# A change to a kernel

A Trainium2 kernel in raw Bass. Each change is traced through the code before it is run; then its result is given, and at the end why.

## The inputs

From the reference program:

~~~python
D_MODEL = 1024
BATCH = 1
SEQ = 256
DEPTH = 1
DEC_BATCH = 8
DEC_SEQ = 8
PAST_LEN = 2048
PAGE_SIZE = 128
GLA_HEADS = 4
GLA_DK = D_MODEL // 8
GLA_DV = D_MODEL // 4
GLA_KEY = GLA_HEADS * GLA_DK
GLA_VAL = GLA_HEADS * GLA_DV
GATE_RANK = 16
GATE_NORMALIZER = 16.0
GLA_CHUNK = 64
RMS_EPS = 1e-6
POOL_GROUPS = 4
POOL_WIDTH = D_MODEL // 2
POOL_GC = POOL_WIDTH // POOL_GROUPS
POOL_WINDOWS = (2, 4, 8, 16)
POOL_WMAX = 16
POOL_BUF = POOL_WMAX - 1
N_EXPERTS = 32
TOP_K = 4
D_FF = D_MODEL
SWIGLU_LIMIT = 7.0
GLU_ALPHA = 1.702
MOE_BLOCK = 128
LN_EPS = 1e-5
DEEPNORM_ALPHA = (2.0 * DEPTH) ** 0.25
DEEPNORM_BETA = (8.0 * DEPTH) ** -0.25
IN_SIZES = (GLA_KEY, GLA_KEY, GLA_VAL, GATE_RANK, GLA_VAL, POOL_WIDTH, D_MODEL, D_MODEL)
N_IN = sum(IN_SIZES)
kernel_name = 'gla_pool_gated_moe_deepnorm_step'
~~~

The reference program's inputs, by name, type and shape:

~~~text
x_prompt: float32 [1, 256, 1024]
x_sample: float32 [8, 8, 1024]
state_gla: float32 [1, 8, 4, 128, 256]
state_pool: float32 [1, 8, 15, 512]
w_in: float32 [1, 1024, 5648]
w_gk2: float32 [1, 16, 512]
b_gk: float32 [1, 512]
gla_norm_w: float32 [1, 256]
w_branch_gla: float32 [1, 1024, 1024]
w_pool_grp: float32 [1, 4, 128, 128]
pool_scale: float32 [1, 512]
w_branch_pool: float32 [1, 512, 1024]
b_gates: float32 [1, 2048]
w_out: float32 [1, 1024, 1024]
ln1_g: float32 [1, 1024]
ln1_b: float32 [1, 1024]
w_router: float32 [1, 1024, 32]
b_router: float32 [1, 32]
w_gu: float32 [1, 32, 1024, 2048]
b_gu: float32 [1, 32, 2048]
w_down: float32 [1, 32, 1024, 1024]
b_down: float32 [1, 32, 1024]
ln2_g: float32 [1, 1024]
ln2_b: float32 [1, 1024]
~~~

## The kernel

This version passes the check below. Parts that the changes do not touch are left out, as marked.

~~~python
from contextlib import ExitStack
import concourse.bass as bass
from concourse import mybir
D = 1024
KC = D // 128
NP, B, L = 256, 8, 8
NS = B * L
NT = NP + NS
HEADS, DK, DV = 4, 128, 256
C = 64
PBUF = 15
WMAX = 16
# ... lines 13 to 28 left out
MIX_UNITS = ([("k", i) for i in range(2)] + [("q", i) for i in range(2)] + [("v", i) for i in range(4)]
             + [(kind, i) for i in range(4) for kind in ("g", "ga")]
             + [("u", i) for i in range(2)] + [("ba", i) for i in range(4)] + [("gb", i) for i in range(4)]
             + [("bb", i) for i in range(2)]
# ... lines 33 to 35 left out
NMIX = len(MIX_UNITS)
UP_UNITS, DOWN_UNITS = KC, KC // 2
EXP_UNITS = UP_UNITS + DOWN_UNITS
COL0 = {"q": 0, "k": 512, "v": 1024, "lr": 2048, "g": 2064, "u": 3088, "ga": 3600, "gb": 4624}
PRODUCTS = ([("xt", i) for i in range(KC)] + [("k", i) for i in range(4)] + [("lr",), ("cols",)] + [("q", 0)]
            + [("gk", i) for i in range(4)] + [("q", i) for i in range(1, 4)] + [("bgt",)]
# ... lines 42 to 52 stand in the diff
            + [("rk",), ("cnt",), ("gwt",)])
NO = {p: n for n, p in enumerate(PRODUCTS)}
LAST_USE = [len(range(i, len(PRODUCTS), 8)) for i in range(8)]
def unit_at(n):
    if n < UP_UNITS:
        return True, 0, n
# ... lines 59 to 65 left out
NCST = 0
for _name, _n in (("ident", 128), ("ones", 128), ("pmask", 128), ("smask", 64), ("upto", 128),
                  ("iota64", 64), ("iota32", 32), ("bmask", B), ("rcnt", 64)):
    CST[_name] = (NCST, _n)
    NCST += _n
def constants():
    import numpy as np
    c = np.zeros((128, NCST), np.float32)
# ... lines 74 to 78 left out
    put("ident", p[:, None] == i)
    put("ones", 1.0)
    put("pmask", (p[:, None] // C == i // C) & (p[:, None] <= i))
    j = np.arange(64)
    put("smask", (p[:, None] // L == j // L) & (p[:, None] <= j))
# ... lines 84 to 86 left out
    put("bmask", p[:, None] // L == np.arange(B))
# ... lines 88 to 90 left out
    starts[:, :, 0:NP:C] = 0.0
    starts[:, :, NP:NT:L] = 0.0
# ... lines 93 to 96 left out
XT = 0
QR = 2560
KR = 3840
# ... lines 100 to 102 left out
BB = 7680
# ... lines 104 to 106 left out
KLT = 13312
OT = 14848
WRT = GA2 + 640
SP = 17408
SS = 19456
G = 21504
SO = 24064
RMS = SO + 2048
CONST = 26624
BGU = CONST + NCST
# ... lines 117 to 120 left out
ARENA = MISC + 64
# ... lines 122 to 145 left out
def build(nc, x_p, x_s, state_gla, state_pool, w_in, w_gk2, b_gk, gla_norm_w, w_bgla, w_grp, pool_scale,
          w_bpool, b_gates, w_out, ln1_g, ln1_b, w_router, b_router, w_gu, b_gu, w_down, b_down, ln2_g, ln2_b,
          c_cols, c_starts, c_lists, y_p, y_s, ngp, npp, ngs, nps):
# ... lines 149 to 154 left out
    with ExitStack() as ctx:
        def sem(name):
            return ctx.enter_context(nc.semaphore(name))
        f32r = mybir.dt.float32r
        with nc.sbuf_tensor("arena_r", [128, ARENA], f32r) as ar_r, \
                nc.sbuf_tensor("ring_r", [128, MORE_AT, UNIT], f32r) as ring_r:
            pass
        ar = ctx.enter_context(nc.sbuf_tensor("arena", [128, ARENA], f32))
# ... lines 163 to 166 left out
        ps = [ctx.enter_context(nc.psum_tensor(f"bank{i}", [128, 512], f32)) for i in range(8)]
        def reg(at, n, *dims, p=128, p0=0):
            v = ar[p0:p0 + p, at:at + n]
            if len(dims) == 1:
                v = v.rearrange("p (a b) -> p a b", a=dims[0])
            if len(dims) == 2:
                v = v.rearrange("p (a b c) -> p a b c", a=dims[0], b=dims[1])
            return v
        def cst(name, p=128, n=None):
            at, full = CST[name]
            return ar[0:p, CONST + at:CONST + at + (n or full)]
        ident = cst("ident")
        def reg_r(at, n, dim):
            return ar_r[:, at:at + n].rearrange("p (a b) -> p a b", a=dim)
        xt = (reg_r(XT, KC * NT, KC),
# ... lines 182 to 188 stand in the diff
        ke = reg(KE, HEADS * NT, HEADS)
        bb = reg(BB, HEADS * NT, HEADS)
        ee = reg(EE, HEADS * NT, HEADS)
        xr = reg(VR, 3 * D, 3)
        v = xr
        klt = reg(KLT, 3 * 512, 3)
# ... lines 195 to 201 left out
        sp_st = reg(SP, 2 * 4 * DV, 2, 4)
        ss_st = [reg(SS, B * DV, B), reg(SO, B * DV, B)]
        gs = reg(G, 8 * NT, 8)
        ga = [reg(QE + (2 + i) * NT, NT) if i < 6 else reg(GA2 + (i - 6) * NT, NT) for i in range(8)]
        gb = reg(OT, 8 * NT, 8)
        klm = reg(KR, B * DK, B, p=NS)
        po = reg(KR, 4 * NT, 4)
        up_pad = reg(BB, 4 * (PBUF + NP), 4)
        us_pad = reg(KLT, 4 * B * (PBUF + L), 4, B)
        spb = reg(SP, 512, p=B * PBUF)
        wgrp = reg(SP + 512, 512, 4)
        wrt = reg(WRT, 256, KC)
        pool_out_p = ar[0:PBUF, SP + 1024:SP + 1536]
        pool_out_s = ar[0:NS, SS:SS + 512]
        ln1 = (reg(KR, D), reg(BB, D))
        ln2 = (reg(LN2, D), reg(LN2 + D, D))
        wlr = reg(KE, KC * 16, KC)
        wgk2 = ar[0:16, KE + 128:KE + 640]
        lrt = ar[0:16, KE + 640:KE + 960]
        rows = ar[0:26, KE + 960:KE + 1088]
        bgu_rows = ar[0:NE, G:G + 2048]
        bdn_rows = ar[0:NE, BDR:BDR + D]
        gwt = ar[0:NE, GWT:GWT + NT]
        bgu = reg(BGU, 512, 16)
# ... lines 226 to 230 left out
        xgt = reg(XGT, 1024, KC)
        onehot = reg(OH, 3 * 128, 3)
        onehot_w = reg(OHW, 3 * 128, 3)
        actt = reg(ACTT, 512, KC)
        g1 = reg(G1, 512, KC)
        u1 = reg(U1, 512, KC)
        sg = reg(SG, 512, KC)
# ... lines 238 to 247 left out
        lists = ar[0:1, LISTS:LISTS + 2 * NID]
        found = ar[0:1, LISTS + 2 * NID:LISTS + 4 * NID]
# ... lines 250 to 256 left out
        sm = reg(MISC + 30, 3 * TOPK, 3)
        rsum = reg(MISC + 42, 3)
        top24 = ar[0:1, LISTS + 4 * NID:LISTS + 4 * NID + RANKS]
        low = ar[0:1, LISTS + 4 * NID + RANKS:LISTS + 4 * NID + 2 * RANKS]
        filled = [sem(f"slot{i}_filled") for i in range(SLOTS)]
        bank_full = [sem(f"bank{i}_full") for i in range(8)]
        bank_free = [sem(f"bank{i}_free") for i in range(8)]
        x_in = sem("x_in")
        cst_in = sem("cst_in")
        small_in = sem("small_in")
        bgu_in = sem("bgu_in")
        starts_in = sem("starts_in")
        ss_in = [sem(f"ss_in{i}") for i in range(HEADS)]
        x_again = sem("x_again")
        late_in = sem("late_in")
        ln1_in = sem("ln1_in")
# ... lines 273 to 278 left out
        xt_ready = sem("xt_ready")
# ... lines 280 to 294 left out
        v_ready = sem("v_ready")
        sig_ready = sem("sig_ready")
        g_ready = sem("g_ready")
        at_ready = sem("at_ready")
        klt_ready = sem("klt_ready")
# ... lines 300 to 307 left out
        u_ready = sem("u_ready")
        pb_ready = sem("pb_ready")
        po_ready = sem("po_ready")
        pg_ready = sem("pg_ready")
        pool_out_ready = sem("pool_out_ready")
        gb_ready = sem("gb_ready")
# ... lines 314 to 347 left out
        def full(name):
            n = NO[name]
            return bank_full[n % 8], n // 8 + 1
        def freed(name):
            return bank_free[NO[name] % 8]
        def bank(name):
            return ps[NO[name] % 8]
# ... lines 355 to 360 left out
        for kind, i in MIX_UNITS:
# ... lines 362 to 365 left out
            elif kind == "bb":
# ... lines 367 to 370 left out
        for n, (kind, i) in enumerate(MIX_UNITS[:NSPLIT - 2]):
            for half in range(2):
                if kind == "v":
                    p = ("v", i, 2)
                elif MIX_UNITS[n + 2][0] == "bb":
# ... lines 376 to 379 left out
        def parts(n):
            chunks = 4 if MIX_UNITS[n][0] == "bb" else KC
# ... lines 382 to 388 left out
        FREE_AFTER = ([None] * MORE + [("gb", 7)] * 2 + [LAST[u] for u in MIX_UNITS[-8:-4]] + [LAST[("bb", 1)]] * 2
# ... lines 390 to 403 left out
        def by_chunk(view, t):
            if t == 0:
                return view[:, :, 0:NP].rearrange("p h (c i) -> p h c i", i=C)
            return view[:, :, NP:NT].rearrange("p h (c i) -> p h c i", i=L)
        block = ctx.enter_context(nc.Block())
        @block.sync
        def _(sp):
# ... lines 411 to 419 stand in the diff
                    at = 0
                    for vec, count in ((b_gates, 16), (b_gk, 4), (gla_norm_w, 2), (pool_scale, 4)):
                        sp.dma_start(rows[at:at + count, :], vec[0, :].rearrange("(c p) -> c p", p=128)).then_inc(small_in, 16)
                        at += count
                if n >= RING:
                    sp.wait_ge(*full(LAST[MIX_UNITS[n - RING]]))
                dst = ring[:, n % RING, :]
                if kind in COL0:
                    src = w_in[0, :, COL0[kind] + 256 * i:COL0[kind] + 256 * (i + 1)]
                    sp.dma_start(dst.rearrange("p (c n) -> p c n", c=KC),
                                 src.rearrange("(c p) n -> p c n", p=128)).then_inc(filled[n % RING], 16)
                elif kind == "bb":
                    src = w_bpool[0, :, 512 * i:512 * (i + 1)]
                    sp.dma_start(dst.rearrange("p (c n) -> p c n", c=4),
                                 src.rearrange("(c p) n -> p c n", p=128)).then_inc(filled[n % RING], 16)
                else:
                    w = w_bgla if kind == "ba" else w_out
                    src = w[0, :, 256 * i:256 * (i + 1)]
                    sp.dma_start(dst.rearrange("p (c n) -> p c n", c=KC),
                                 src.rearrange("(c p) n -> p c n", p=128)).then_inc(filled[n % RING], 16)
            def load_unit(is_up, e, j, pos):
                s = POSITIONS[pos]
                dst = slot_view(pos)
                if is_up:
                    src = w_gu[0, ds(e, 1), j * 128:(j + 1) * 128, :].rearrange("e p n -> p (e n)")
                    sp.dma_start(dst, src).then_inc(filled[s], 16)
                else:
                    src = w_down[0, ds(e, 1), j * 256:(j + 1) * 256, :].rearrange("e (c p) n -> p (e c) n", p=128)
                    sp.dma_start(dst.rearrange("p (c n) -> p c n", c=2), src).then_inc(filled[s], 16)
            def next_unit(n, m=None):
# ... lines 450 to 453 left out
                sp.wait_ge(up_used if was_up else down_used, count)
                is_up, e, j = unit_at(n)
                load_unit(is_up, e if m is None else m * PERIOD + e, j, n % SLOTS)
            sp.wait_ge(stored_s, 16 * HEADS)
            sp.wait_ge(stored_p, 16 * HEADS)
            sp.wait_ge(po_ready, 5)
            sp.wait_ge(stored, 16 * 2)
            sp.wait_ge(late_in, 16 * (3 + B))
            for n in range(SLOTS):
                if n >= MORE:
                    sp.wait_ge(*full(FREE_AFTER[n]))
# ... lines 465 to 468 left out
            with sp.Fori(0, (NE - 3) // PERIOD) as loop:
                m = sp.snap(loop)
# ... lines 471 to 474 left out
            sp.wait_ge(lists_ready, 1)
            count = sp.value_load(n_later[0:1, 0:1], min_val=0, max_val=RANKS)
            with sp.If(count > 0):
                with sp.Fori(0, count) as b:
                    e = sp.value_load(later[0:1, 1, ds(b, 1)], min_val=0, max_val=NE - 1)
                    sp.wait_ge(down_used, b * DOWN_UNITS + NE * DOWN_UNITS)
                    for j in range(EXP_UNITS):
                        load_unit(j < UP_UNITS, e, j if j < UP_UNITS else j - UP_UNITS, j)
            for t, (t0, n) in enumerate(TILES):
                sp.wait_ge(y_final, 2 * t + 2)
                dst = y_p[0, t0:t0 + n, :] if t < 2 else y_s.rearrange("b s d -> (b s) d")
                sp.dma_start(dst, y[0:n, t, :]).then_inc(y_stored, 16)
            sp.wait_ge(y_stored, 16 * 3)
            sp.wait_ge(stored_s, 16 * 4)
# ... lines 489 to 494 stand in the diff
            def load_states(h):
                pool.dma_start(ss_st[h % 2], state_gla[0, :, h, :, :].rearrange("b d v -> d b v"))\
                    .then_inc(ss_in[h], 16)
            load_states(0)
            load_states(1)
# ... lines 500 to 512 left out
            pool.dma_start(nps[0, :, 0:PBUF - L, :], state_pool[0, :, L:PBUF, :]).then_inc(stored, 16)
            pool.wait_ge(pool_out_ready, 2)
            pool.dma_start(npp[0, 0, :, :], pool_out_p).then_inc(stored, 16)
            for b in range(B):
                pool.dma_start(nps[0, b, PBUF - L:PBUF, :], pool_out_s[b * L:(b + 1) * L, :]).then_inc(late_in, 16)
            pool.wait_ge(late_in, 16 * (3 + B))
            pool.wait_ge(*full(("ba", 7)))
            for t, (t0, n) in enumerate(TILES):
                src = x_p[0, t0:t0 + n, :] if t < 2 else x_s.rearrange("b s d -> (b s) d")
                pool.dma_start(xr[0:n, t, :], src).then_inc(x_again, 16)
# ... lines 523 to 528 stand in the diff
            pool.dma_start(ln2[0], ln2_g[0:1, :].broadcast_to([128, D])).then_inc(ln2_in, 16)
            pool.dma_start(ln2[1], ln2_b[0:1, :].broadcast_to([128, D])).then_inc(ln2_in, 16)
            pool.wait_ge(stored, 16 * 2)
        @block.tensor
        def _(pe):
            mm = nc.tensor.matmul
            def claim(name):
                n = NO[name]
                if n >= 8:
                    pe.wait_ge(bank_free[n % 8], n // 8)
                return ps[n % 8]
# ... lines 540 to 542 left out
            def weights_times(kind, i, rhs, chunks=KC, per_unit=2, between=None):
                n = UNIT_NO[(kind, i // per_unit)]
                w = parts(n)[1:]
                split(n, (i % per_unit) * 2 // per_unit)
                o = claim((kind, i))
                f0 = (i % per_unit) * 128
                for c in range(chunks):
                    if between is not None:
                        between(c)
                    for a, b in THREE:
                        last = mm(o[:, 0:NT], w[a][:, c, f0:f0 + 128], rhs[b][:, c, :],
                                  start=c == 0 and a + b == 0, stop=c == chunks - 1 and a == 1)
                last.then_inc(full((kind, i))[0], 1)
            pe.wait_ge(cst_in, 16)
            pe.wait_ge(x_in, 48)
            for c in range(KC):
                o = claim(("xt", c))
# ... lines 560 to 569 stand in the diff
                for a, b in THREE:
                    last = mm(o[:, 0:NT], wlr_parts[a][:, c, :], xt[b][:, c, :],
                              start=c == 0 and a + b == 0, stop=c == KC - 1 and a == 1)
            last.then_inc(full(("lr",))[0], 1)
            o = claim(("cols",))
            nc.tensor.transpose(o[:, 0:26], rows, ident[0:26, 0:26]).then_inc(full(("cols",))[0], 1)
            weights_times("q", 0, xt)
            pe.wait_ge(lr_ready, 1)
            for i in range(4):
                o = claim(("gk", i))
                mm(o[:, 0:NT], wgk2[:, i * 128:(i + 1) * 128], lrt, start=True, stop=True)\
                    .then_inc(full(("gk", i))[0], 1)
            for i in range(1, 4):
                weights_times("q", i, xt)
            pe.wait_ge(bgu_in, 16)
            o = claim(("bgt",))
            for c in range(16):
                last = nc.tensor.transpose(o[:, c * NE:(c + 1) * NE], bgu_rows[:, c * 128:(c + 1) * 128],
                                           ident[0:NE, 0:NE])
            last.then_inc(full(("bgt",))[0], 1)
            def tokens_times(kind, j, t, acts):
                w = unit(kind, j).rearrange("p (c n) -> p c n", c=KC)
                t0 = TILES[t][0]
                o = claim((kind, j, t))
                for c in range(KC):
                    last = mm(o[:, 0:256], acts[c][:, t0:t0 + 128], w[:, c, :], start=c == 0, stop=c == KC - 1)
                last.then_inc(full((kind, j, t))[0], 1)
            def samples_times(kind, s, acts, counted=None):
                name = (kind + "s", s)
                o = claim(name)
                for c in range(KC):
                    if counted is not None:
                        pe.wait_ge(counted, c + 1)
                    for side in range(2):
                        w = unit(kind, 2 * s + side).rearrange("p (c n) -> p c n", c=KC)
                        last = mm(o[side * NS:(side + 1) * NS, 0:256], acts[c][:, NP:NT], w[:, c, :],
                                  start=c == 0, stop=c == KC - 1)
                last.then_inc(full(name)[0], 1)
            for j in range(4):
# ... lines 609 to 611 left out
                for t in range(3):
                    t0 = (0, 128, NT - 128)[t]
                    o = claim(("v", j, t))
                    for c in range(KC):
                        for a, b in THREE:
                            last = mm(o[:, 0:256], xt[a][:, c, t0:t0 + 128], w[b][:, c, :],
                                      start=c == 0 and a + b == 0, stop=c == KC - 1 and a == 1)
                    last.then_inc(full(("v", j, t))[0], 1)
            pe.wait_ge(qk_ready, 4)
            for t, (t0, n) in enumerate(TILES):
                o = claim(("a", t))
                for h in range(HEADS):
                    last = mm(o[0:n, h * n:(h + 1) * n], ke[:, h, t0:t0 + n], qe[:, h, t0:t0 + n], start=True, stop=True)
                last.then_inc(full(("a", t))[0], 1)
            for t, (t0, n) in enumerate(TILES):
                o = claim(("kt", t))
# ... lines 628 to 644 stand in the diff
                    def one(b):
                        s0 = NP + b * L
                        mm(outs[vc][:, s0:s0 + L], ss_st[h % 2][:, b, vc * 128:(vc + 1) * 128],
# ... lines 648 to 654 stand in the diff
                    f0 = h * DV + vc * 128
                    for t, (t0, n) in enumerate(TILES):
                        mm(o[:, t0:t0 + n], v[0:n, t, f0:f0 + 128], at_[0:n, t, h * n:(h + 1) * n],
                           start=False, stop=False, skip_group_check=True)
                    for c in range(1, NP // C):
                        last = mm(o[:, c * C:(c + 1) * C], sp_st[:, h % 2, c - 1, vc * 128:(vc + 1) * 128],
                                  q[:, h, c * C:(c + 1) * C], start=False, stop=c == NP // C - 1,
# ... lines 662 to 664 left out
                for i in range(4):
                    o = claim(("kvs", h, i))
                    for half in range(2):
                        last = mm(o[:, half * DV:(half + 1) * DV], klm[:, 2 * i + half, :],
                                  v[0:NS, 2, h * DV:(h + 1) * DV], start=True, stop=True)
                    last.then_inc(full(("kvs", h, i))[0], 1)
                weights_times("ga", 2 * h, xt)
                weights_times("ga", 2 * h + 1, xt)
                pe.wait_ge(sq_ready, 2 * h + 2)
                o = claim(("rms", h))
                for vc in range(2):
                    last = mm(o[:, 0:NT], cst("ones"), sq[:, vc, :], start=vc == 0, stop=vc == 1)
                last.then_inc(full(("rms", h))[0], 1)
            for i in range(4):
                weights_times("u", i, xt)
            pe.wait_ge(o_split, 2)
            for i in range(8):
                weights_times("ba", i, o_parts)
            pe.wait_ge(late_in, 48)
            o = claim(("pb",))
            for g in range(4):
                last = nc.tensor.transpose(o[:, g * 120:(g + 1) * 120], spb[:, g * 128:(g + 1) * 128],
                                           ident[0:120, 0:120])
            last.then_inc(full(("pb",))[0], 1)
            pe.wait_ge(u_ready, 4)
            o = claim(("up",))
            for g in range(4):
                last = nc.tensor.transpose(o[0:PBUF, g * 128:(g + 1) * 128], up_pad[:, g, NP:NP + PBUF], ident)
            last.then_inc(full(("up",))[0], 1)
            pe.wait_ge(po_ready, 1)
            o = claim(("us",))
# ... lines 696 to 707 stand in the diff
            def turn_h(t, h_count, ht_count):
                t0, n = TILES[t]
                for half in range(2):
                    pe.wait_ge(h_ready, h_count + half)
                    o = claim(("ht", t, half))
                    for c in range(4):
                        f0 = (4 * half + c) * 128
                        last = nc.tensor.transpose(o[:, c * n:(c + 1) * n], hrow[0:n, t, f0:f0 + 128], ident[0:n, 0:n])
                    last.then_inc(full(("ht", t, half))[0], 1)
                o = claim(("lg", t))
                pe.wait_ge(ht_ready, ht_count)
                for c in range(KC):
                    last = mm(o[0:n, 0:NE], ot[:, c, t0:t0 + n], wrt[:, c, :], start=c == 0, stop=c == KC - 1)
# ... lines 721 to 733 left out
            o = claim(("rk",))
            for t, (t0, n) in enumerate(TILES):
                for s in range(t):
                    mm(o[:, t * NE:(t + 1) * NE], cst("ones"), msk[:, s, :], start=s == 0, stop=False)
                last = mm(o[:, t * NE:(t + 1) * NE], cst("upto", p=n), msk[0:n, t, :], start=t == 0, stop=True)
            last.then_inc(full(("rk",))[0], 1)
            o = claim(("cnt",))
            for t, (t0, n) in enumerate(TILES):
                last = mm(o[0:1, 0:NE], cst("ones", p=n, n=1), msk[0:n, t, :], start=t == 0, stop=t == 2)
            last.then_inc(full(("cnt",))[0], 1)
            def gather(pair_count):
                pe.wait_ge(onehot_ready, pair_count)
                for c in range(KC):
                    for t, (t0, n) in enumerate(TILES):
                        last = mm(ps[6 + c // 4][:, (c % 4) * 128:(c % 4 + 1) * 128], hrow[0:n, t, c * 128:(c + 1) * 128],
                                  onehot[0:n, t, :], start=t == 0, stop=t == 2)
                last.then_inc(gathered, 1)
            def turn_slots(pair_count):
                pe.wait_ge(onehot_w_ready, pair_count)
                for t, (t0, n) in enumerate(TILES):
                    last = nc.tensor.transpose(ps[5][:, t0:t0 + n], onehot_w[0:n, t, :], ident[0:n, 0:n])
# ... lines 755 to 862 left out
        def _(act):
# ... lines 864 to 877 left out
            for c in range(KC):
                act.wait_ge(*full(("xt", c)))
                A(xt[0][:, c, :], bank(("xt", c))[:, 0:NT], ACT.Copy).then_inc(xt_high, 1)
# ... lines 881 to 884 left out
            A(wlr_parts[0].rearrange("p c (r n) -> p c r n", n=16), wlr.unsqueeze(2).broadcast_to([128, KC, 8, 16]), ACT.Copy)                .then_inc(wlr_high, 1)
            high_part(1, 0)
            high_part(1, 1)
            for i in range(4):
                act.wait_ge(*full(("k", i)))
                A(k[:, i, :], bank(("k", i))[:, 0:NT], ACT.Copy).then_inc(freed(("k", i)), 1)
                high_after(("k", i))
            act.wait_ge(*full(("lr",)))
            A(lrt, bank(("lr",))[0:16, 0:NT], ACT.Copy).then_inc(lr_ready, 1)
            act.wait_ge(lr_ready, 1)
            act.sem_inc(freed(("lr",)), 1)
# ... lines 896 to 900 left out
            act.sem_inc(qk_in, 1)
# ... lines 902 to 904 left out
            act.wait_ge(xt_ready, KC)
# ... lines 906 to 913 left out
            A(qe[:, :, :], bb[:, :, :], ACT.Exp, scale=1.0 / 16).then_inc(exp_ready, 1)
            A(ke[:, :, :], bb[:, :, :], ACT.Exp, scale=-1.0 / 16).then_inc(exp_ready, 1)
# ... lines 916 to 919 left out
            for t, (t0, n) in enumerate(TILES):
                act.wait_ge(*full(("kt", t)))
                A(klt[0:n, t, :], bank(("kt", t))[0:n, :], ACT.Copy).then_inc(klt_ready, 1)
            act.wait_ge(klt_ready, 3)
            for t in range(3):
                act.sem_inc(freed(("kt", t)), 1)
            for name in PRODUCTS[NO[("v", 0, 0)]:NO[("v", 3, 2)] + 1]:
                act.wait_ge(freed(name), NO[name] // 8 + 1)
            act.sem_inc(v_ready, 1)
            for h in range(HEADS):
                for i in (2 * h, 2 * h + 1):
                    act.wait_ge(*full(("g", i)))
                    A(gs[:, i, :], bank(("g", i))[:, 0:NT], ACT.Sigmoid).then_inc(sig_ready, 1)
# ... lines 933 to 935 left out
                for vc in range(2):
                    act.wait_ge(*full(("o", h, vc)))
                    A(sq[:, vc, :], bank(("o", h, vc))[:, 0:NT], ACT.Square).then_inc(sq_ready, 1)
                    A(ot[:, 2 * h + vc, :], bank(("o", h, vc))[:, 0:NT], ACT.Copy).then_inc(freed(("o", h, vc)), 1)
                for i in (2 * h, 2 * h + 1):
                    act.wait_ge(*full(("ga", i)))
                    A(ga[i], bank(("ga", i))[:, 0:NT], ACT.Sigmoid, bias=cols[:, i:i + 1])\
# ... lines 943 to 947 left out
                A(rms, bank(("rms", h))[:, 0:NT], ACT.Sqrt, bias=eps_rms, scale=1.0 / DV)\
                    .then_inc(freed(("rms", h)), 1)
            act.wait_ge(freed(("ga", 7)), NO[("ga", 7)] // 8 + 1)
            act.sem_inc(ga_ready, 1)
# ... lines 952 to 955 left out
            for i in range(4):
                act.wait_ge(*full(("u", i)))
                A(up_pad[:, i, PBUF:], bank(("u", i))[:, 0:NP], ACT.Copy)
                A(us_pad[:, i, :, PBUF:], bank(("u", i))[:, NP:NT].rearrange("p (b s) -> p b s", s=L), ACT.Copy)\
                    .then_inc(u_ready, 1)
                high_after(("u", i))
            act.wait_ge(u_ready, 4)
            for i in range(4):
                act.sem_inc(freed(("u", i)), 1)
            for i in range(8):
                high_after(("ba", i))
            for name, dst, n in ((("up",), pool_out_p, PBUF), (("us",), pool_out_s, NS)):
                act.wait_ge(*full(name))
                A(dst, bank(name)[0:n, :], ACT.Copy).then_inc(pool_out_ready, 1)
# ... lines 970 to 985 stand in the diff
                    act.wait_ge(*full(("ht", t, half)))
                    A(ot[:, 4 * half:4 * half + 4, t0:t0 + n],
                      bank(("ht", t, half))[:, 0:4 * n].rearrange("p (c n) -> p c n", n=n), ACT.Copy)\
                        .then_inc(ht_ready, 1)
            for i, t in enumerate(ORDER):
# ... lines 991 to 995 left out
                for half in range(2):
                    act.sem_inc(freed(("ht", t, half)), 1)
# ... lines 998 to 1052 left out
        def _(dve):
# ... lines 1054 to 1064 left out
            def low_after(p):
                for n, half in AFTER.get(p, ()):
                    low_part(n, half)
            V.memset(eps_rms, RMS_EPS)
            V.memset(eps_ln, LN_EPS)
            for c in range(KC):
                dve.wait_ge(*full(("xt", c)))
                dve.wait_ge(xt_high, c + 1)
                V.tensor_tensor(xt[1][:, c, :], bank(("xt", c))[:, 0:NT], xt[0][:, c, :], ALU.subtract)\
                    .then_inc(xt_ready, 1)
# ... lines 1075 to 1078 left out
            V.tensor_tensor(wlr_parts[1].rearrange("p c (r n) -> p c r n", n=16),
                            wlr.unsqueeze(2).broadcast_to([128, KC, 8, 16]),
                            wlr_parts[0].rearrange("p c (r n) -> p c r n", n=16), ALU.subtract).then_inc(wlr_ready, 1)
            dve.wait_ge(xt_ready, KC)
            for c in range(KC):
                dve.sem_inc(freed(("xt", c)), 1)
            low_part(1, 0)
            low_part(1, 1)
            for i in range(4):
                low_after(("k", i))
            dve.wait_ge(*full(("cols",)))
            V.tensor_copy(cols, bank(("cols",))[:, 0:26]).then_inc(freed(("cols",)), 1)
            dve.wait_ge(freed(("cols",)), NO[("cols",)] // 8 + 1)
            low_after(("q", 0))
            for i in range(4):
                dve.wait_ge(*full(("gk", i)))
                V.tensor_scalar(bb[:, i, :], bank(("gk", i))[:, 0:NT], cols[:, 16 + i:17 + i], None, ALU.add)\
                    .then_inc(freed(("gk", i)), 1)
            for i in range(4):
                dve.wait_ge(freed(("gk", i)), NO[("gk", i)] // 8 + 1)
            V.scalar_tensor_tensor(ee[:, :, :], bb[:, :, :], -1.0, bb[:, :, :], ALU.mult, ALU.max).then_inc(z_ready, 1)
            for i in range(1, 4):
                low_after(("q", i))
            dve.wait_ge(soft_ready, 1)
            link(V.scalar_tensor_tensor(bb[:, :, :], bb[:, :, :], 0.0, ee[:, :, :], ALU.min, ALU.subtract))
            dve.wait_ge(starts_in, 32)
            link(V.tensor_tensor_scan(reg(EE, HEADS * NT), starts, reg(BB, HEADS * NT), 0.0, ALU.mult, ALU.add))
            for t, n in ((0, C), (1, L)):
                cum, dif, rest = by_chunk(ee, t), by_chunk(bb, t), by_chunk(bl, t)
                shape = list(cum.shape)
# ... lines 1109 to 1128 stand in the diff
                for h in range(HEADS):
                    last = V.copy_predicated(at_[0:n, t, h * n:(h + 1) * n], m, bank(("a", t))[0:n, h * n:(h + 1) * n])
                last.then_inc(at_ready, 1)
            dve.wait_ge(at_ready, 3)
            for t in range(3):
# ... lines 1134 to 1145 stand in the diff
                    name = ("kv", h, c % 2)
                    src = bank(name)[:, (c // 2) * DV:(c // 2 + 1) * DV]
                    dve.wait_ge(*full(name))
                    if c == 0:
                        V.tensor_copy(sp_st[:, h % 2, 0, :], src).then_inc(sp_ready, 1)
                    else:
                        dve.wait_ge(sp_ready, 4 * h + c)
                        V.scalar_tensor_tensor(sp_st[:, h % 2, c, :], sp_st[:, h % 2, c - 1, :], dec[:, h, c:c + 1],
                                               src, ALU.mult, ALU.add).then_inc(sp_ready, 1)
# ... lines 1155 to 1166 stand in the diff
                    ins = V.scalar_tensor_tensor(ss_st[h % 2][:, b, :], ss_st[h % 2][:, b, :], dec[:, h, 4 + b:5 + b],
                                                 bank(name)[:, (b % 2) * DV:(b % 2 + 1) * DV], ALU.mult, ALU.add)
                    if b % 2:
                        ins.then_inc(freed(name), 1)
                for i in range(4):
                    name = ("kvs", h, i)
                    dve.wait_ge(freed(name), NO[name] // 8 + 1)
                dve.sem_inc(ss_ready, 1)
                for i in (2 * h, 2 * h + 1):
                    low_after(("ga", i))
                dve.wait_ge(freed(("rms", h)), NO[("rms", h)] // 8 + 1)
                link(V.reciprocal(rms, rms))
                for vc in range(2):
                    dve.wait_ge(freed(("o", h, vc)), NO[("o", h, vc)] // 8 + 1)
                    i = 2 * h + vc
                    dve.wait_ge(freed(("g", i)), NO[("g", i)] // 8 + 1)
                    last = V.scalar_tensor_tensor(ot[:, i, :], ot[:, i, :], cols[:, 20 + vc:21 + vc], rms,
                                                  ALU.mult, ALU.mult)
                link(last)
                V.tensor_tensor(ot[:, 2 * h:2 * h + 2, :], ot[:, 2 * h:2 * h + 2, :], gs[:, 2 * h:2 * h + 2, :],
                                ALU.mult).then_inc(ot_ready, 1)
            V.memset(up_pad[:, :, 0:PBUF], 0.0).then_inc(pads_zero, 1)
            for half in range(2):
                dve.wait_ge(o_high, half + 1)
                V.tensor_tensor(o_parts[1][:, 4 * half:4 * half + 4, :], ot[:, 4 * half:4 * half + 4, :],
# ... lines 1192 to 1197 stand in the diff
                V.tensor_tensor(ga[i], ga[i], bank(("ba", i))[:, 0:NT], ALU.mult)\
                    .then_inc(freed(("ba", i)), 1)
                low_after(("ba", i))
            dve.wait_ge(*full(("pb",)))
            V.tensor_copy(us_pad[:, :, :, 0:PBUF].rearrange("p g b r -> p (g b) r"),
# ... lines 1203 to 1211 stand in the diff
                ws = reg(at + PBUF + NP, B * (PBUF + L), B)
                win.append((reg(at, PBUF + NP), ws))
            for g in range(4):
                cp, cs = up_pad[:, g, :], us_pad[:, g, :, :]
                lo = 0
                for s in range(g + 1):
# ... lines 1218 to 1220 left out
                    V.tensor_tensor(np_[:, lo:], cp[:, lo:], cp[:, lo - step:PBUF + NP - step], ALU.add)
                    link(V.tensor_tensor(ns_[:, :, lo:], cs[:, :, lo:], cs[:, :, lo - step:PBUF + L - step], ALU.add))
                    cp, cs = np_, ns_
                w = 2.0 ** -(g + 1)
                at = CST["rcnt"][0] + CONST + 16 * g
                link(V.tensor_tensor(win[(g + 1) % 2][0][:, 0:16], cp[:, PBUF:PBUF + 16], ar[:, at:at + 16], ALU.mult))
                V.tensor_tensor(po[:, g, 0:16], win[(g + 1) % 2][0][:, 0:16], up_pad[:, g, PBUF:PBUF + 16], ALU.subtract)
                V.scalar_tensor_tensor(po[:, g, 16:NP], cp[:, PBUF + 16:], w, up_pad[:, g, PBUF + 16:], ALU.mult,
                                       ALU.subtract)
                V.scalar_tensor_tensor(po[:, g, NP:NT].rearrange("p (b s) -> p b s", s=L), cs[:, :, PBUF:], w,
# ... lines 1231 to 1237 stand in the diff
                dve.wait_ge(pg_high, g + 1)
                V.scalar_tensor_tensor(pg[1][:, g, :], bank(("grp", g))[:, 0:NT], cols[:, 22 + g:23 + g], pg[0][:, g, :],
                                       ALU.mult, ALU.subtract).then_inc(pg_ready, 1)
# ... lines 1241 to 1246 stand in the diff
                ins = V.tensor_tensor(gb[:, i, :], gb[:, i, :], bank(("bb", i))[:, 0:NT], ALU.mult)
                ins.then_inc(freed(("bb", i)), 1)
                dve.wait_ge(freed(("bb", i)), NO[("bb", i)] // 8 + 1)
                V.tensor_tensor(ga[i], ga[i], gb[:, i, :], ALU.add).then_inc(merged, 1)
            dve.wait_ge(x_again, 48)
            normed = [0]
# ... lines 1253 to 1255 left out
            def layer_norm(src, dst, n, count, done, gain, bias):
# ... lines 1257 to 1259 left out
                link(V.scalar_tensor_tensor(dst, src, mv[0:n, 0:1], gain[0:n], ALU.subtract, ALU.mult))
                dve.wait_ge(std_ready, count)
                link(V.reciprocal(rstd[0:n], rstd[0:n]))
                for half in range(2):
                    d = dst[:, half * 512:(half + 1) * 512]
                    V.scalar_tensor_tensor(d, d, rstd[0:n], bias[0:n, half * 512:(half + 1) * 512],
                                           ALU.mult, ALU.add).then_inc(done, 1)
            def route(i, t):
                n = TILES[t][1]
                dve.wait_ge(*full(("lg", t)))
                link(V.tensor_tensor(lg[0:n, t, :], bank(("lg", t))[0:n, 0:NE], brt[0:n], ALU.add))
                link(V.max(mx[0:n], lg[0:n, t, :]))
                V.max_index(top_idx[0:n, :], mx[0:n], lg[0:n, t, :]).then_inc(freed(("lg", t)), 1)
                dve.wait_ge(freed(("lg", t)), NO[("lg", t)] // 8 + 1)
# ... lines 1274 to 1283 left out
            for s in range(2):
                dve.wait_ge(*full(("outs", s)))
                for side in range(2):
                    j = 2 * s + side
                    part = xr[0:NS, 2, j * 256:(j + 1) * 256]
                    last = V.scalar_tensor_tensor(part, part, ALPHA, bank(("outs", s))[side * NS:(side + 1) * NS, 0:256],
                                                  ALU.mult, ALU.add)
                last.then_inc(freed(("outs", s)), 1)
                dve.wait_ge(freed(("outs", s)), NO[("outs", s)] // 8 + 1)
                stats(xr[0:NS, 2, :], NS, s)
            layer_norm(xr[0:NS, 2, :], hrow[0:NS, 2, :], NS, 1, h_ready, *ln1)
            for t in range(2):
                for j in range(4):
# ... lines 1297 to 1300 left out
                    dve.wait_ge(freed(("out", j, t)), NO[("out", j, t)] // 8 + 1)
# ... lines 1302 to 1311 left out
            V.tensor_tensor(rank[:, :, 0:NE], bank(("rk",))[:, 0:3 * NE].rearrange("p (t e) -> p t e", t=3), msk,
                            ALU.mult).then_inc(freed(("rk",)), 1)
            dve.wait_ge(freed(("rk",)), NO[("rk",)] // 8 + 1)
# ... lines 1315 to 1327 left out
            def gated(idx, e, base):
# ... lines 1329 to 1340 left out
                V.scalar_tensor_tensor(u1[:, :, :], u1[:, :, :], 1.0, g1[:, :, :], ALU.add, ALU.mult).then_inc(blk, 1)
                dve.wait_ge(blk, base + 4)
                dve.wait_ge(swish_ready, idx + 1)
                V.tensor_tensor(actt[:, :, :], u1[:, :, :], sg[:, :, :], ALU.mult).then_inc(act_ready, 1)
# ... lines 1345 to 1390 left out
            dve.sem_inc(soft4_done, 1)
# ... lines 1392 to 1408 left out
            dve.sem_inc(freed(("cnt",)), 1)
            dve.wait_ge(*full(("gwt",)))
            V.tensor_copy(gwt, bank(("gwt",))[0:NE, 0:NT]).then_inc(gwt_ready, 1)
            dve.wait_ge(gwt_ready, 1)
            dve.sem_inc(freed(("gwt",)), 1)
            keep_up(0)
            for t, (t0, n) in enumerate(TILES):
                for i in range(2):
                    dve.wait_ge(yb_full, 2 * t + i + 1)
                    V.scalar_tensor_tensor(y[0:n, t, i * 512:(i + 1) * 512], hrow[0:n, t, i * 512:(i + 1) * 512], ALPHA,
                                           ps[2 + 2 * t + i][0:n, :], ALU.mult, ALU.add).then_inc(yb_used, 1)
# ... lines 1420 to 1467 left out
~~~

## The check

Each version is built for the chip and then run in the instruction-level simulator with its race detector on. The run must end, and the outputs must be finite and agree with the reference within bounds. A version can fail by a data race, a semaphore race, a deadlock, NaN or inf, wrong values, a read of memory that it has not written, or a refusal by the build. The simulator fills memory that was never written with NaN and refuses most reads of bytes that still belong to an earlier tile. The race detector takes semaphore waits and drains, with what follows from them, as order. Queue order serves between TensorE's matmuls and transposes, except in the row-tile case below; on another engine it does not order a compute instruction's write after an earlier compute instruction's read, whatever the distance. It also counts as data races, when nothing orders them, two engines on one PSUM bank and 32-partition quadrant, reads included; two matmuls from different row tiles of one tiling mode into one bank and quadrant; and two Pool instructions in which different Q7 cores both read or both write the same 16 partitions, the cores being counted from each operand's start partition. A wait on an engine's compute instruction covers its earlier compute instructions. Most reads of SBUF or PSUM bytes last written under another tensor's name are refused, padding included.

## Change 1, to the kernel above

~~~diff
--- before.py
+++ after.py
@@ -42,11 +42,11 @@
             + [("v", j, t) for j in range(4) for t in range(3)]
             + [("a", t) for t in range(3)] + [("kt", t) for t in range(3)]
             + [x for h in range(HEADS) for x in
-               [("kv", h, 0), ("kv", h, 1), ("o", h, 0), ("o", h, 1), ("g", 2 * h), ("g", 2 * h + 1)]
+               [("o", h, 0), ("o", h, 1), ("g", 2 * h), ("kv", h, 0), ("kv", h, 1), ("g", 2 * h + 1)]
                + [("kvs", h, i) for i in range(4)] + [("ga", 2 * h), ("ga", 2 * h + 1), ("rms", h)]]
             + [("u", i) for i in range(4)] + [("ba", i) for i in range(8)]
-            + [("pb",), ("up",), ("us",)] + [("gb", i) for i in range(8)] + [("grp", i) for i in range(4)]
-            + [("bb", i) for i in range(8)]
+            + [("pb",), ("up",), ("us",)] + [("gb", i) for i in range(6)] + [("grp", i) for i in range(4)]
+            + [("gb", i) for i in range(6, 8)] + [("bb", i) for i in range(8)]
             + [("outs", 0), ("outs", 1)] + [("out", j, 0) for j in range(4)]
             + [("ht", 2, 0), ("ht", 2, 1), ("lg", 2)] + [("out", j, 1) for j in range(4)]
             + [x for t in range(2) for x in [("ht", t, 0), ("ht", t, 1), ("lg", t)]]
@@ -182,7 +182,7 @@
               ring_r[:, XLOW:XLOW + 2, :].rearrange("p s n -> p (s n)")[:, 0:KC * NT].rearrange("p (a b) -> p a b", a=KC))
         wlr_parts = (reg_r(WLR, KC * 128, KC), reg_r(WLR + KC * 128, KC * 128, KC))
         o_parts = (reg_r(VR, 8 * NT, 8), reg_r(OT, 8 * NT, 8))
-        pg = (reg_r(QR, 4 * NT, 4), reg_r(XT, 4 * NT, 4))
+        pg = (reg_r(QR, 4 * NT, 4), reg_r(KLT, 4 * NT, 4))
         q = reg(QR, HEADS * NT, HEADS)
         k = reg(KR, HEADS * NT, HEADS)
         qe = reg(QE, HEADS * NT, HEADS)
@@ -411,9 +411,10 @@
             for t, (t0, n) in enumerate(TILES):
                 src = x_p[0, t0:t0 + n, :] if t < 2 else x_s.rearrange("b s d -> (b s) d")
                 sp.dma_start(xr[0:n, t, :], src).then_inc(x_in, 16)
-            sp.dma_start(ar[:, CONST:CONST + NCST], c_cols).then_inc(cst_in, 16)
+            sp.dma_start(ident, c_cols[:, 0:128]).then_inc(cst_in, 16)
             for n, (kind, i) in enumerate(MIX_UNITS):
                 if n == 1:
+                    sp.dma_start(ar[:, CONST + 128:CONST + NCST], c_cols[:, 128:]).then_inc(cst_in, 16)
                     sp.dma_start(wlr, w_in[0, :, COL0["lr"]:COL0["lr"] + 16].rearrange("(c p) n -> p c n", p=128))\
                         .then_inc(small_in, 16)
                     sp.dma_start(wgk2, w_gk2[0, :, :]).then_inc(small_in, 16)
@@ -489,6 +490,7 @@
             sp.wait_ge(stored_p, 16 * 4)
         @block.gpsimd
         def _(pool):
+            pool.wait_ge(x_in, 48)
             pool.dma_start(bgu_rows, b_gu[0, :, :]).then_inc(bgu_in, 16)
             pool.dma_start(starts, c_starts).then_inc(starts_in, 16)
             pool.dma_start(brt, b_router[0:1, :].broadcast_to([128, NE])).then_inc(starts_in, 16)
@@ -523,6 +525,7 @@
             pool.wait_ge(*full(("grp", 3)))
             pool.dma_start(ln1[0], ln1_g[0:1, :].broadcast_to([128, D])).then_inc(ln1_in, 16)
             pool.dma_start(ln1[1], ln1_b[0:1, :].broadcast_to([128, D])).then_inc(ln1_in, 16)
+            pool.wait_ge(*full(("bb", 7)))
             pool.dma_start(lists, c_lists).then_inc(late_in, 16)
             pool.wait_ge(*full(("lg", 1)))
             pool.dma_start(bdn_rows, b_down[0, :, :]).then_inc(bgu_in, 16)
@@ -560,10 +563,11 @@
                 for t, (t0, n) in enumerate(TILES):
                     last = nc.tensor.transpose(o[:, t0:t0 + n], xr[0:n, t, c * 128:(c + 1) * 128], ident[0:n, 0:n])
                 last.then_inc(full(("xt", c))[0], 1)
-            pe.wait_ge(xt_ready, KC)
-            for i in range(4):
+            weights_times("k", 0, xt, between=lambda c: pe.wait_ge(xt_ready, c + 1))
+            for i in range(1, 4):
                 weights_times("k", i, xt)
             pe.wait_ge(small_in, 16 * 6)
+            pe.wait_ge(cst_in, 32)
             pe.wait_ge(wlr_ready, 1)
             o = claim(("lr",))
             for c in range(KC):
@@ -628,17 +632,7 @@
                 for h in range(HEADS):
                     last = nc.tensor.transpose(o[0:n, h * 128:(h + 1) * 128], k[:, h, t0:t0 + n], ident)
                 last.then_inc(full(("kt", t))[0], 1)
-            pe.wait_ge(klt_ready, 3)
-            pe.wait_ge(v_ready, 1)
-            pe.wait_ge(at_ready, 3)
             for h in range(HEADS):
-                for half in range(2):
-                    o = claim(("kv", h, half))
-                    for c2 in range(2):
-                        p0 = half * C
-                        last = mm(o[:, c2 * DV:(c2 + 1) * DV], klt[p0:p0 + C, c2, h * 128:(h + 1) * 128],
-                                  v[p0:p0 + C, c2, h * DV:(h + 1) * DV], start=True, stop=True)
-                    last.then_inc(full(("kv", h, half))[0], 1)
                 outs = [claim(("o", h, vc)) for vc in range(2)]
                 pe.wait_ge(ss_in[h], 16)
                 def old_states(vc):
@@ -648,7 +642,19 @@
                            q[:, h, s0:s0 + L], start=b == 0, stop=False, skip_group_check=True)
                     return one
                 weights_times("g", 2 * h, xt, between=old_states(0))
+                if h == 0:
+                    pe.wait_ge(klt_ready, 3)
+                    pe.wait_ge(v_ready, 1)
+                for half in range(2):
+                    o = claim(("kv", h, half))
+                    for c2 in range(2):
+                        p0 = half * C
+                        last = mm(o[:, c2 * DV:(c2 + 1) * DV], klt[p0:p0 + C, c2, h * 128:(h + 1) * 128],
+                                  v[p0:p0 + C, c2, h * DV:(h + 1) * DV], start=True, stop=True)
+                    last.then_inc(full(("kv", h, half))[0], 1)
                 weights_times("g", 2 * h + 1, xt, between=old_states(1))
+                if h == 0:
+                    pe.wait_ge(at_ready, 3)
                 pe.wait_ge(sp_ready, 4 * (h + 1))
                 for vc in range(2):
                     o = outs[vc]
@@ -696,12 +702,14 @@
             for g in range(4):
                 last = nc.tensor.transpose(o[0:NS, g * 128:(g + 1) * 128], po[:, g, NP:NT], ident)
             last.then_inc(full(("us",))[0], 1)
-            for i in range(8):
+            for i in range(6):
                 weights_times("gb", i, xt)
             for g in range(4):
                 pe.wait_ge(po_ready, g + 2)
                 o = claim(("grp", g))
                 mm(o[:, 0:NT], wgrp[:, g, :], po[:, g, :], start=True, stop=True).then_inc(full(("grp", g))[0], 1)
+            for i in range(6, 8):
+                weights_times("gb", i, xt)
             pe.wait_ge(pg_ready, 4)
             for i in range(8):
                 weights_times("bb", i, pg, chunks=4, per_unit=4)
@@ -970,16 +978,21 @@
             act.wait_ge(pool_out_ready, 2)
             for name in (("up",), ("us",)):
                 act.sem_inc(freed(name), 1)
-            for i in range(8):
+            def keep_gb(i):
                 act.wait_ge(*full(("gb", i)))
                 A(gb[:, i, :], bank(("gb", i))[:, 0:NT], ACT.Sigmoid, bias=cols[:, 8 + i:9 + i])\
                     .then_inc(freed(("gb", i)), 1)
                 high_after(("gb", i))
-            act.sem_inc(gb_ready, 1)
+            for i in range(6):
+                keep_gb(i)
             for g in range(4):
                 act.wait_ge(*full(("grp", g)))
                 A(pg[0][:, g, :], bank(("grp", g))[:, 0:NT], ACT.Copy, scale=cols[:, 22 + g:23 + g])\
                     .then_inc(pg_high, 1)
+            for i in range(6, 8):
+                keep_gb(i)
+            act.wait_ge(freed(("gb", 7)), NO[("gb", 7)] // 8 + 1)
+            act.sem_inc(gb_ready, 1)
             def turned_h(t):
                 t0, n = TILES[t]
                 for half in range(2):
@@ -1109,20 +1122,20 @@
                 V.tensor_tensor(dif, cum, cum[:, :, :, n // 2:n // 2 + 1].broadcast_to(shape), ALU.subtract)
                 last = V.tensor_tensor(rest, cum[:, :, :, n - 1:n].broadcast_to(shape), cum, ALU.subtract)
             last.then_inc(diff_ready, 1)
+            dve.wait_ge(*full(("bgt",)))
+            V.tensor_copy(reg(BGU, 512), bank(("bgt",))[:, :]).then_inc(freed(("bgt",)), 1)
             low_after(("v", 0, 2))
             dve.wait_ge(exp_ready, 4)
             dve.wait_ge(qk_in, 1)
             V.tensor_tensor(qe[:, :, :], qe[:, :, :], q[:, :, :], ALU.mult).then_inc(qk_ready, 1)
             V.tensor_tensor(ke[:, :, :], ke[:, :, :], k[:, :, :], ALU.mult).then_inc(qk_ready, 1)
+            low_after(("v", 1, 2))
             V.tensor_tensor(q[:, :, :], q[:, :, :], eb[:, :, :], ALU.mult).then_inc(qk_ready, 1)
             V.tensor_tensor(k[:, :, :], k[:, :, :], bl[:, :, :], ALU.mult).then_inc(qk_ready, 1)
             V.tensor_copy(dec[:, :, 0:4].rearrange("p h (c a) -> p h c a", a=1), by_chunk(eb, 0)[:, :, :, C - 1:C])
             link(V.tensor_copy(dec[:, :, 4:12].rearrange("p h (c a) -> p h c a", a=1), by_chunk(eb, 1)[:, :, :, L - 1:L]))
             link(V.memset(reg(BB, 1536), 0.0))
-            dve.wait_ge(*full(("bgt",)))
-            V.tensor_copy(reg(BGU, 512), bank(("bgt",))[:, :]).then_inc(freed(("bgt",)), 1)
-            for j in range(1, 4):
-                low_after(("v", j, 2))
+            low_after(("v", 2, 2))
             for t, (t0, n) in enumerate(TILES):
                 dve.wait_ge(*full(("a", t)))
                 m = cst("pmask" if t < 2 else "smask", p=n).bitcast(i32)
@@ -1134,12 +1147,21 @@
                 dve.sem_inc(freed(("a", t)), 1)
             dve.wait_ge(klt_ready, 3)
             dve.wait_ge(*full(("kt", 2)))
+            def silu(i):
+                dve.wait_ge(*full(("g", i)))
+                dve.wait_ge(sig_ready, i + 1)
+                V.tensor_tensor(gs[:, i, :], gs[:, i, :], bank(("g", i))[:, 0:NT], ALU.mult)\
+                    .then_inc(freed(("g", i)), 1)
+                low_after(("g", i))
             for h in range(HEADS):
                 if h:
                     dve.wait_ge(*full(("kvs", h - 1, 3)))
                 V.tensor_tensor(klm, klt[0:NS, 2, h * 128:(h + 1) * 128].unsqueeze(1).broadcast_to([NS, B, DK]),
                                 cst("bmask", p=NS).unsqueeze(2).broadcast_to([NS, B, DK]), ALU.mult)\
                     .then_inc(klm_ready, 1)
+                if h == 0:
+                    low_after(("v", 3, 2))
+                silu(2 * h)
                 if h >= 2:
                     dve.wait_ge(stored_p, 16 * (h - 1))
                 for c in range(4):
@@ -1155,12 +1177,7 @@
                 dve.wait_ge(sp_ready, 4 * h + 4)
                 dve.sem_inc(freed(("kv", h, 0)), 1)
                 dve.sem_inc(freed(("kv", h, 1)), 1)
-                for i in (2 * h, 2 * h + 1):
-                    dve.wait_ge(*full(("g", i)))
-                    dve.wait_ge(sig_ready, i + 1)
-                    V.tensor_tensor(gs[:, i, :], gs[:, i, :], bank(("g", i))[:, 0:NT], ALU.mult)\
-                        .then_inc(freed(("g", i)), 1)
-                    low_after(("g", i))
+                silu(2 * h + 1)
                 dve.wait_ge(*full(("kvs", h, 3)))
                 for b in range(B):
                     name = ("kvs", h, b // 2)
@@ -1192,6 +1209,10 @@
                                 o_parts[0][:, 4 * half:4 * half + 4, :], ALU.subtract).then_inc(o_split, 1)
             for i in range(4):
                 low_after(("u", i))
+            dve.wait_ge(u_ready, 4)
+            for g in range(4):
+                last = V.tensor_copy(po[:, g, NP:NT].rearrange("p (b s) -> p b s", s=L), us_pad[:, g, :, PBUF:])
+            last.then_inc(po_ready, 1)
             dve.wait_ge(ga_ready, 1)
             for i in range(8):
                 dve.wait_ge(*full(("ba", i)))
@@ -1203,9 +1224,6 @@
                           bank(("pb",))[:, 0:480].rearrange("p (g r) -> p g r", r=PBUF)).then_inc(freed(("pb",)), 1)
             dve.wait_ge(u_ready, 4)
             dve.wait_ge(freed(("pb",)), NO[("pb",)] // 8 + 1)
-            for g in range(4):
-                last = V.tensor_copy(po[:, g, NP:NT].rearrange("p (b s) -> p b s", s=L), us_pad[:, g, :, PBUF:])
-            last.then_inc(po_ready, 1)
             dve.wait_ge(*full(("us",)))
             win = []
             for at in (SS + 512, SS + 512 + (PBUF + NP) + B * (PBUF + L)):
@@ -1231,7 +1249,7 @@
                                        us_pad[:, g, :, PBUF:], ALU.mult, ALU.subtract).then_inc(po_ready, 1)
                 dve.wait_ge(po_ready, g + 2)
                 low_after(("gb", g))
-            for i in range(4, 8):
+            for i in range(4, 6):
                 low_after(("gb", i))
             for g in range(4):
                 dve.wait_ge(*full(("grp", g)))
@@ -1241,6 +1259,8 @@
             dve.wait_ge(pg_ready, 4)
             for g in range(4):
                 dve.sem_inc(freed(("grp", g)), 1)
+            for i in range(6, 8):
+                low_after(("gb", i))
             dve.wait_ge(gb_ready, 1)
             for i in range(8):
                 dve.wait_ge(*full(("bb", i)))
~~~

### Trace

1. Hunks in order.
- PRODUCTS: each head's order becomes o0, o1, g(2h), kv0, kv1, g(2h+1); the four grp products move before gb6 and gb7. Bank numbers shift.
- `pg[1]` moves from XT to KLT, 1280 floats, under the name `ar_r`.
- SP: the constant load splits into `ident` (first) and the rest (at n == 1), both incrementing `cst_in` by 16.
- Pool: new `wait_ge(x_in, 48)`; new wait on full(bb,7) before the `lists` load.
- PE: k0 waits `xt_ready` per chunk; new `wait_ge(cst_in, 32)`; kv matmuls move between the two g products; the `klt_ready`, `v_ready` and `at_ready` waits move into h == 0; gb splits 6 + 2 around grp.
- ACT: gb splits the same way; `gb_ready` follows a wait on freed(gb,7).
- DVE: the bgt copy moves earlier; `low_after` calls are spread out; `silu` splits; the `po` sample copy moves earlier; `low_after` for gb6 and gb7 moves after grp.

2. `cst_in`. Increments after the change:
- `sp.dma_start(ident, c_cols[:, 0:128]).then_inc(cst_in, 16)`
- `sp.dma_start(ar[:, CONST + 128:CONST + NCST], c_cols[:, 128:]).then_inc(cst_in, 16)`

PE's first line stays `pe.wait_ge(cst_in, 16)`, followed by `pe.wait_ge(x_in, 48)` and the xt transposes, which read `ident[0:n, 0:n]`. Can the value 16 be met by something other than the ident load?

3. SP's stream by hand: three x loads (`x_in`), the ident load, trip n = 0 (unit load on `filled[0]`), then trip n = 1, which opens with the second constant load. The only wait in the loop is under `if n >= RING:`, and it stands after the `if n == 1:` block. The whole stretch from the x loads to the loop head is printed in the diff, and trip 0 cannot wait on unit −RING. So SP issues the second load with no wait on `cst_in` or on anything PE does. Both DMAs are in flight on one semaphore.

4. The Trainium skill, "DMA: Bandwidth & Descriptors", states that each participating DMA engine adds its own 1, that completion is not FIFO per issuing engine, and that with two DMAs on one semaphore a wait for the first 16 can be filled by the later DMA's early completions. Both loads span 128 partitions and use 16 engines, so the semaphore climbs from 0 to 32 in single steps. A count of 16 can be, for example, 9 from the first load and 7 from the second. PE's wait is not ordered before the second load's increments. The `x_in` wait does not help, because those DMAs were issued earlier and say nothing of ident. The new `pe.wait_ge(cst_in, 32)` comes only after the k products. The wait for 16 can therefore be met by different increments, and it is the first instruction on PE's queue. Its consequence is a read of `ident` with no established order to its write.

5. Other constant readers. DVE reads `pmask` after `full(("a", t))`, and `bmask` and `rcnt` later; all follow PE's wait for 32. Readers of constants in omitted ACT and DVE lines cannot be traced.

6. Bank numbers. Counts: xt 0–7, k 8–11, lr 12, cols 13, q0 14, gk 15–18, q1–3 19–21, bgt 22, v 23–34, a 35–37, kt 38–40. Head 0 starts at 41: o0 41, o1 42, g0 43, kv0 44, kv1 45, g1 46, kvs 47–50, ga 51–52, rms 53. Claim n waits for the release of n − 8.
- o0 and o1 need v 33 and 34 freed; g0 needs a0; kv0 and kv1 need a1 and a2; g1 needs kt0. DVE frees the a banks after `at_ready` reaches 3, before its head loop.
- kvs2 (49) needs o0 (41), freed by ACT after full(o,0,0), which PE signals before the kvs loop. ga0 (51) needs g0, freed in `silu(0)`. ga1 (52) and rms (53) need kv0 and kv1, freed after `sp_ready` 4.
- Head 1: o0 54 needs g1 (46), o1 55 needs kvs0 (47), g2 56 needs kvs1, kv 57 and 58 need kvs2 and kvs3. DVE frees all of them within its head 0 trip. Head 3 starts at 80 with the same offsets.

PE claims in PRODUCTS order and no cycle appears among the printed claims. kv0 and kv1 read row tiles 0 and 64 and write banks 4 and 5, which are distinct.

7. Removed waits. `klt_ready` and `v_ready` now precede the first kv matmul, and `at_ready` precedes the first read of `at_`. `old_states(0)` reads `q`, covered by `pe.wait_ge(qk_ready, 4)`, and `ss_st`, covered by `ss_in[h]`. DVE's `silu(2h)` needs full(g,2h), which PE signals before kv, and PE needs `sp_ready` only after g(2h+1); that order is consistent. Whether `low_after(("v", 3, 2))` and `low_after(("g", i))` supply the splits PE needs in time depends on `AFTER` and `split`, which are left out.

8. `weights_times("k", 0, xt, between=...)`: chunk c waits `xt_ready >= c + 1`, which one DVE instruction per chunk increments after `xt_high >= c + 1`. Both parts are covered. The claim of k0 (n = 8) comes before the chunks and needs freed(xt,0), which DVE sends after `dve.wait_ge(xt_ready, KC)`; this depends only on the xt products, so nothing blocks.

9. `pg[1]` at KLT occupies 13312–14592, below OT at 14848. `us_pad` is 4·8·23 = 736 floats at KLT. Its last DVE readers are the window instructions, each group closed by `dve.wait_ge(po_ready, g + 2)` before the `pg[1]` writes; ACT's writes to it are covered by `u_ready`. No printed reader of `us_pad` follows. The move is needed because gb6 and gb7 now read `xt` at XT after grp. PE reads `pg` after `pg_ready` 4, under the name that wrote it.

10. Pool section numbering: u 93–96, ba 97–104, pb 105, up 106, us 107, gb0–5 108–113, grp 114–117, gb6–7 118–119, bb 120–127. grp0 needs up, grp1 needs us, grp2 and grp3 need gb0 and gb1; gb6 and gb7 need gb2 and gb3; bb2–bb5 need the grp banks, freed after `pg_ready` 4. All are released earlier by ACT or DVE. ACT and DVE on a grp bank are separated by `pg_high`. ACT's new wait on freed(gb,7) makes `gb_ready` a completion signal.

11. The early `po` copy writes KR, reading `us_pad[:, g, :, PBUF:]` after `u_ready` 4. KR's previous user `klm` was read by the kvs matmuls, and DVE waited on full(kvs,3,3). The bgt copy writes BGU after full(bgt), which PE signals without needing later DVE work. Pool's new waits only delay it: `x_in` reaches 48 from SP alone, and full(bb,7) needs nothing printed that Pool issues after it.

12. Weighing. Steps 6 to 11 close on printed lines, apart from the omitted split bookkeeping. The fault of steps 2 to 4 is structural: two unordered DMAs feed `cst_in` while PE's first wait asks for half of the total. It is met before any other changed code runs. It could be reported as a data race on `ident`, but the ambiguous wait comes first. The forecast is a semaphore race on `cst_in` at `pe.wait_ge(cst_in, 16)`.

Verdict before the run: it fails with a semaphore race (chance of passing: 6 in 100).

### Result

The version failed with a semaphore race.

~~~text
SemaphoreRace: PE (I-795) waits for semaphore $133 cst_in >= 16, which can be met by SP (I-55) (incremented it to 16) and also by SP (I-57) (incremented it to 32): on hardware the wait may pass after either.
~~~

## Trying a fix

Step 4 found this. The message's 16 is the `ident` load's value (SP I-55), 32 the second constant load's (SP I-57), and PE I-795 waits between them. A separate semaphore for the second load mends it without holding SP's weight loads.

~~~diff
--- before.py
+++ after.py
@@ -264,4 +264,5 @@
         x_in = sem("x_in")
         cst_in = sem("cst_in")
+        cst_rest_in = sem("cst_rest_in")
         small_in = sem("small_in")
         bgu_in = sem("bgu_in")
@@ -415,5 +416,5 @@
             for n, (kind, i) in enumerate(MIX_UNITS):
                 if n == 1:
-                    sp.dma_start(ar[:, CONST + 128:CONST + NCST], c_cols[:, 128:]).then_inc(cst_in, 16)
+                    sp.dma_start(ar[:, CONST + 128:CONST + NCST], c_cols[:, 128:]).then_inc(cst_rest_in, 16)
                     sp.dma_start(wlr, w_in[0, :, COL0["lr"]:COL0["lr"] + 16].rearrange("(c p) n -> p c n", p=128))\
                         .then_inc(small_in, 16)
@@ -568,5 +569,5 @@
                 weights_times("k", i, xt)
             pe.wait_ge(small_in, 16 * 6)
-            pe.wait_ge(cst_in, 32)
+            pe.wait_ge(cst_rest_in, 16)
             pe.wait_ge(wlr_ready, 1)
             o = claim(("lr",))
~~~

Only the `ident` load now raises `cst_in`, so PE's wait for 16 names the full landing of that load. The other constants have one load and one wait, ahead of the printed products that lead to `pmask` and `bmask`. The patch takes one more semaphore out of the 256 on the core, of which some are reserved, and the number already used is not printed. The larger risk is a fault the first wait hid, in the left-out split bookkeeping or in the regions around KLT. Chance of passing: 77 in 100.

The patched version passed the check.

The run confirms that giving the second load its own `cst_rest_in` cures the fault: each of the two PE waits now asks for the full count of one printed load. Nothing printed is given up, since the split load stays and SP gains no wait; the cost is one semaphore. The try's words "waits between them" are wrong as an order: nothing places PE I-795 between the two loads. The other shared counts whose increments are printed show no like slip; the stores that raise `stored_p` and `stored_s` stand in left-out lines. The patched version was not run on a chip.

## Why change 1 failed

The deciding rule comes from the Trainium skill, "DMA: Bandwidth & Descriptors": a later DMA's early engine completions can fill the count that an earlier DMA was meant to supply. Before the change the same wait was safe, because the printed code had one DMA on `cst_in` and 16 was its full count. A chip could be harmed: the xt transposes could read `ident` before all its partitions land (not run).

The trace in hindsight. Step 8 gives one false reason: the release of freed(xt,0) does not depend only on the xt products, since in DVE's queue it stands behind the subtraction into `wlr_parts[1]`, which reads `wlr`, loaded by SP at `n == 1`, and ACT's `wlr_parts[0]`. Nothing printed in that chain needs k0, so the conclusion that nothing blocks stands. Step 4 decided the case, resting on the stream order of step 3; the bank numbers of steps 6 and 10 recount correctly (head 0 at 41, 13 products a head, gb0–5 at 108–113, bb at 120–127). The doubts over left-out lines in steps 5, 7, 9 and 11 (omitted constant readers, `AFTER` and `split`, readers of `us_pad`, Pool's later work) are settled for the checker: the patched version differs from the failing one only in the semaphore lines. Step 3 took `RING` as above 0 from the indexing `n - RING`, its value being unprinted; the `if n == 1:` block precedes that wait in any case. Step 12 is also wrong that the fault is met before any other changed code runs: Pool's new `pool.wait_ge(x_in, 48)` is first on its own queue and is not ordered after PE's wait. The trace named no second fault, and the run showed none.

To carry over. When a second DMA comes onto a semaphore, as when one DMA is split so that a part can be used earlier, check each wait that asks for less than the total. Every increment that the wait does not count must be ordered after the wait, or after the increments that it counts; failing that, the wait must ask for the total, or the other DMA needs such an order or a semaphore of its own.
